# A change to a kernel

A Trainium2 kernel in Tile. Each change is traced through the code before it is run; then its result is given, and at the end why.

## The inputs

From the reference program:

~~~python
D_MODEL = 1024
BATCH = 1
SEQ = 256
DEPTH = 1
GLA_HEADS = 4
GLA_DK = D_MODEL // 2
GLA_DV = D_MODEL
GLA_DKH = GLA_DK // GLA_HEADS
GLA_DVH = GLA_DV // GLA_HEADS
GATE_RANK = 16
GATE_TAU = 16.0
CHUNK = 64
CONV_DIM = D_MODEL
CONV_WIDTH = 3
IN_SIZES = (GLA_DK, GLA_DK, GLA_DV, GATE_RANK, GLA_DV, CONV_DIM, CONV_DIM, CONV_DIM, D_MODEL, D_MODEL)
IN_COLS = sum(IN_SIZES)
IN_SPLITS = tuple(int(s) for s in np.cumsum(IN_SIZES)[:-1])
N_GROUPS = 8
EXPERTS_PER_GROUP = 8
N_EXPERTS = N_GROUPS * EXPERTS_PER_GROUP
TOP_K = 2
D_EXPERT = D_MODEL // 2
MOE_BLOCK = 256
EPS = 1e-6
kernel_name = "hybrid_gla_shortconv_hiermoe_adaln"
_drawn_inputs = setup_inputs
def setup_inputs(seed: int = 0) -> dict:
    key = jax.random.key(seed)
    ks = jax.random.split(key, 24)
    D, L = D_MODEL, DEPTH
    def nrm(k, shape, scale):
        return jax.random.normal(k, shape, jnp.float32) * scale
    return {
        "x": nrm(ks[0], (BATCH, SEQ, D), 1.0),
        "c": nrm(ks[1], (BATCH, D), 1.0),
        "mod_w": nrm(ks[2], (L, D, 6 * D), 0.5 * D ** -0.5),
        "mod_b": nrm(ks[3], (L, 6 * D), 0.02),
        "norm1_g": 1.0 + nrm(ks[4], (L, D), 0.02),
        "w_in": nrm(ks[5], (L, D, IN_COLS), D ** -0.5),
        "gate_w2": nrm(ks[6], (L, GATE_RANK, GLA_DK), GATE_RANK ** -0.5),
        "gate_b": nrm(ks[7], (L, GLA_DK), 0.1),
        "gla_norm_g": 1.0 + nrm(ks[8], (L, GLA_DV), 0.02),
        "conv_w": nrm(ks[9], (L, CONV_WIDTH, CONV_DIM), CONV_WIDTH ** -0.5),
        "w_gla_out": nrm(ks[10], (L, GLA_DV, D), GLA_DV ** -0.5),
        "w_conv_out": nrm(ks[11], (L, CONV_DIM, D), CONV_DIM ** -0.5),
        "w_out": nrm(ks[12], (L, D, D), D ** -0.5),
        "norm2_g": 1.0 + nrm(ks[13], (L, D), 0.02),
        "router_group_w": nrm(ks[14], (L, D, N_GROUPS), D ** -0.5),
        "router_group_b": nrm(ks[15], (L, N_GROUPS), 0.01),
        "router_expert_w": nrm(ks[16], (L, D, N_EXPERTS), D ** -0.5),
        "router_expert_b": nrm(ks[17], (L, N_EXPERTS), 0.01),
        "expert_w1": nrm(ks[18], (L, N_EXPERTS, D, D_EXPERT), D ** -0.5),
        "expert_w3": nrm(ks[19], (L, N_EXPERTS, D, D_EXPERT), D ** -0.5),
        "expert_w2": nrm(ks[20], (L, N_EXPERTS, D_EXPERT, D), D_EXPERT ** -0.5),
        "final_norm_g": 1.0 + nrm(ks[21], (D,), 0.02),
    }
def setup_inputs(seed=0):
    import zlib
    import numpy as np
    out = dict(_drawn_inputs(seed))
    spreads = {}
    factors = {'norm1_g': 5.977,
     'gate_w2': 3.72,
     'gate_b': 8.0,
     'gla_norm_g': 64.0,
     'norm2_g': 24.999,
     'router_group_b': 64.0,
     'router_expert_b': 64.0,
     'final_norm_g': 7.704}
    for name, (base, spread) in spreads.items():
        noise = np.random.default_rng([zlib.crc32(name.encode()), seed]).standard_normal(out[name].shape)
        drawn = base * np.exp(spread * noise) if base else spread * noise
        out[name] = __import__('jax').numpy.asarray(drawn.astype(out[name].dtype))
    for name, factor in factors.items():
        out[name] = (out[name] * factor).astype(out[name].dtype)
    return out
~~~

## The kernel

This version passes the check below. Parts that the changes do not touch are left out, as marked.

~~~python
from contextlib import ExitStack
import concourse.bass as bass
import concourse.tile as tile
from concourse import mybir
from concourse._compat import with_exitstack
F32 = mybir.dt.float32
F32R = mybir.dt.float32r
BF = mybir.dt.bfloat16
I32 = mybir.dt.int32
U32 = mybir.dt.uint32
AF = mybir.ActivationFunctionType
OP = mybir.AluOpType
AX = mybir.AxisListType
D = 1024
KT = 8
TOK = 256
TT = 2
H = 4
NE = 64
CAP = 32
EPG = 4
NGRP = NE // EPG
NU = 12
NOV = 15
LASTC = ((0, 512), (512, 256), (768, 128), (896, 128))
LASTN = (2, 2, 4, 4)
NB = 12
WARM = 4
FAR = 8192.0
START = (2, 2, 0, 2, 8)
XS = 38
MODS = (16, 17, 18, 19, 22, 26, 27, 28, 31, 33, 34, 35, 37, 39, 41, 43, 45, 47, 49, 51, 52, 53, 54, 55, 56, 57, 58,
        59, 60, 61, 62, 63)
LA = 5
SPLIT = ("T6", "T7", "T3")
EPS = 1e-6
CB, CN1, CN2, CGG, CCW, CGB, NCOL = 0, 48, 56, 64, 72, 96, 100
class Halves:
    def __init__(self, *parts):
        self.parts = parts
    def rearrange(self, *a, b):
        self.view = [p.rearrange("p (b k) -> p b k", b=b // 2) for p in self.parts]
        return self
    def __getitem__(self, i):
        return self.view[i[1] // 2][:, i[1] % 2, i[2]]
class Stream:
    def __init__(self, nc, pool, ring, blocks, units):
        self.nc, self.pool, self.ring, self.blocks, self.units = nc, pool, ring, blocks, units
        self.nb, self.at, self.last = 0, {}, {}
        self.tiles, self.tags, self.n = {}, {}, 0
    def bfree(self, i):
        if self.nb < len(self.blocks):
# ... lines 53 to 55 left out
            self.nc.sync.dma_start(self.ring[:, i], src)
            return
        if i // 4 not in self.last:
            self.last[i // 4] = self.units[self.n]
# ... lines 60 to 64 left out
    def block(self, *key):
        return self.ring[:, self.at[key]]
    def bdone(self, *key):
        self.bfree(self.at.pop(key))
    def slot(self, tag):
        if isinstance(tag, Halves):
            return tag
        if isinstance(tag, int):
            return self.ring[:, 4 * tag:4 * tag + 4].rearrange("p a b -> p (a b)")
        return self.pool.tile([128, 4096], F32, name="unit", tag=tag)
    def free(self, tag):
        if self.n == len(self.units):
            return
        key, pieces = self.units[self.n]
        self.n += 1
        t = self.slot(tag)
        self.tiles[key], self.tags[key] = t, tag
        if isinstance(t, Halves):
            for i, p in enumerate(t.parts):
                self.nc.sync.dma_start(p, pieces[0][1][:, 2048 * i:2048 * i + 2048])
            return
        for dst, src in pieces:
            self.nc.sync.dma_start(dst(t), src)
    def done(self, key, keep=False):
        tag = self.tags.pop(key)
        del self.tiles[key]
        if not keep and not isinstance(tag, Halves):
            self.free(tag)
        return tag
@with_exitstack
def trunk_kernel(ctx: ExitStack, tc: tile.TileContext, xT: bass.AP, c: bass.AP, modw: bass.AP,
# ... lines 96 to 99 left out
    V, S, T, G = nc.vector, nc.scalar, nc.tensor, nc.gpsimd
    sm = ctx.enter_context(tc.tile_pool(name="sm", bufs=1))
    big = ctx.enter_context(tc.tile_pool(name="big", bufs=1))
    pm = ctx.enter_context(tc.tile_pool(name="pm", bufs=1, space=bass.MemoryType.PSUM))
    pz_cm = tc.tile_pool(name="pz", bufs=1, space=bass.MemoryType.PSUM)
# ... lines 105 to 108 left out
    def mt(*shape):
        i = mring[rot["m"] % len(mring)]
        rot["m"] += 1
        return pm.tile([128, *(shape or (512,))], F32, name="m", tag=f"M{i}")
    def zt(*shape):
        i = rot["z"] % 4
        rot["z"] += 1
        return pz.tile([128, *(shape or (2, TOK))], F32, name="z", tag=f"Z{i}")
    def bcast_rows(ap, n):
        return bass.AP(tensor=ap.tensor, offset=ap.offset, ap=[[0, 128], [1, n]])
    def fl(t):
        return t.rearrange("p a b -> p (a b)")
    worder = ["v0", "v1", "qk0", "qk1", "r0", "r1", "c0", "c1", "h0", "h1", "b0", "b1",
              "a0", "a1", "g0", "g1", "A0", "A1", "C0", "C1", "O0", "O1"]
# ... lines 123 to 129 left out
    for n, b in enumerate(MODS):
        mod_at.setdefault(b, []).append((4 + n // 4, n % 4))
    blocks = []
    for j in range(len(items) + LA):
        if j < len(items):
            kind, n, i = items[j]
            if kind == "v":
                o = 2 * int(n[1:])
                blocks += [(("m", o, i), modw[o, :, 1024 * i:1024 * i + 1024]),
                           (("m", o + 1, i), modw[o + 1, :, 1024 * i:1024 * i + 1024])]
            blocks.append((("w", n, i), win[wpos[n], :, 1024 * i:1024 * i + 1024]))
        for m, i in mod_at.get(j - LA, ()):
            blocks.append((("m", m, i), modw[m, :, 1024 * i:1024 * i + 1024]))
    units = []
    last = NGRP - 1
    for g in range(NGRP):
        for u in range(NU):
            if g < last or u < KT:
                units.append((("e", g, u), [(lambda t: t, ew[g, u])]))
                continue
            w = 4096 // LASTN[u - KT]
            units.append((("e", g, u), [(lambda t, n=n, w=w: t[:, n * w:n * w + w], el[u - KT, :, n * w:n * w + w])
                                        for n in range(LASTN[u - KT])]))
    ring = big.tile([128, NB, 1024], F32, name="ring", tag="R")
    st = Stream(nc, big, ring, blocks, units)
    def unit(*u):
        return st.tiles[u].rearrange("p (b k) -> p b k", b=4)
    xt = big.tile([128, 4, 1024], F32, name="xt", tag="T5")
    cB, scr = xt[:, 2], xt[:, 3]
    xres = xt[:, 0:2].rearrange("p a (k t) -> p (a k) t", t=TOK)
    e11 = big.tile([128, 4096], F32, name="e11", tag="T11")
    crow = e11[0:1, 3072:4096]
    S.dma_start(crow, bass.AP(tensor=c.tensor, offset=c.offset, ap=[[D, 1], [1, D]]))
    for i in range(2):
        nc.sync.dma_start(xres[:, 4 * i:4 * i + 4], xT[:, 4 * i:4 * i + 4])
    colt = sm.tile([128, NCOL], F32, name="colt")
# ... lines 166 to 171 left out
    gt2 = sm.tile([128, 1024], F32, name="gt")
    wrt = gt2[:, 0:576].rearrange("p (k e) -> p k e", k=KT)
    rbt = gt2[:, 576:648]
    for i in range(NB):
        st.bfree(i)
    G.iota(jp, pattern=[[1, 128]], base=0, channel_multiplier=-1)
    onesb = sm.tile([128, 128], BF, name="onesb")
    V.memset(onesb, 1.0)
    cold = zt(512)
    def start_warm(i):
        for _ in range(START[i]):
            T.matmul(cold, onesb, onesb[:, None, :].to_broadcast([128, 4, 128]), start=True, stop=True)
    start_warm(0)
    onesf = sm.tile([128, 128], F32, name="onesf")
    V.memset(onesf, 1.0)
    epsc = sm.tile([128, 1], F32, name="epsc")
    V.memset(epsc, EPS)
    onec = onesf[:, 0:1]
    ident = sm.tile([128, 128], F32, name="ident")
    V.tensor_scalar(ident, jp, 0.0, None, op0=OP.is_equal)
    cmask = sm.tile([128, 128], I32, name="cmask")
    V.tensor_scalar(cmask, jp, 0.0, None, op0=OP.is_ge)
    V.memset(cmask[0:64, 64:128], 0)
    tri = sm.tile([128, 128], BF, name="tri")
    V.tensor_scalar(tri, jp, 0.0, None, op0=OP.is_gt)
    trif = sm.tile([128, 128], BF, name="trif")
    V.scalar_tensor_tensor(trif, ident, -FAR, tri, op0=OP.mult, op1=OP.add)
    io = sm.tile([128, 128], F32, name="io")
    G.iota(io, pattern=[[1, 128]], base=0, channel_multiplier=0, allow_small_or_imprecise_dtypes=True)
    iof = sm.tile([128, CAP], F32, name="iof")
    V.tensor_scalar(iof, io[:, :CAP], FAR, None, op0=OP.subtract)
    iog = sm.tile([128, NGRP + 4], F32, name="iog")
    G.iota(iog, pattern=[[128, NGRP + 4]], base=0, channel_multiplier=0,
           allow_small_or_imprecise_dtypes=True)
    G.memset(smask, 1.0)
    G.memset(smask.rearrange("p (c t) -> p c t", t=64)[:, :, 0:1], 0.0)
    P1 = sm.tile([128, 2, TT, 128], F32, name="P1")
    G.memset(P1, 0.0)
    for h in range(H):
        G.memset(P1[32 * h:32 * h + 1, h // 2, h % 2], 1.0)
    scr2 = sm.tile([128, 256], F32, name="scr2")
    modc = sm.tile([128, 48], F32, name="modc")
    dum = sm.tile([128, 1], F32, name="dum")
    def mod_blk(i, b):
        V.scalar_tensor_tensor(scr, st.block("m", i, b), 1.0, cB, op0=OP.mult, op1=OP.mult,
                               accum_out=modc[:, 4 * i + b:4 * i + b + 1])
        st.bdone("m", i, b)
    def mod_add(i):
        s = slice(4 * i, 4 * i + 4)
        V.tensor_add(modc[:, s], modc[:, s], colt[:, CB + 4 * i:CB + 4 * i + 4])
    t8 = big.tile([128, 2, 2048], F32, name="t8", tag="T8")
    xnt, hf = (t8[:, i].rearrange("p (k t) -> p k t", k=KT) for i in range(2))
    A1 = sm.tile([128, KT], F32, name="A1")
    hhl = big.tile([128, 2, KT, TOK], F32R, name="hhl", tag="T4")
    hl = (hhl[:, 0], hhl[:, 1])
    b1 = sm.tile([128, KT], F32, name="b1")
    ngb = sm.tile([128, H], F32, name="ngb")
    def xnorm(k):
        V.tensor_mul(xnt[:, k], xres[:, k], rstd1 if k else pr1[:, :TOK])
    def mods(k):
        for i in range(2):
            mod_blk(2 * (k // 4) + i, k % 4)
    def h_mod(k):
        i, b = k // 4, k % 4
        S.activation(A1[:, k:k + 1], modc[:, 8 * i + b:8 * i + b + 1], AF.Identity,
                     scale=colt[:, CN1 + k:CN1 + k + 1], bias=b1[:, k:k + 1])
        sh = modc[:, 8 * i + 4 + b:8 * i + 5 + b]
        S.activation(sh, sh, AF.Identity, bias=colt[:, CB + 8 * i + 4 + b:CB + 8 * i + 5 + b])
        S.activation(hf[:, k], xnt[:, k], AF.Identity, scale=A1[:, k:k + 1], bias=sh)
        S.copy(hl[0][:, k], hf[:, k])
    def h_lo(k):
        V.tensor_sub(hl[1][:, k], hf[:, k], hl[0][:, k].bitcast(F32))
    for i in range(2):
        ps = mt()
        T.matmul(ps, onesf[0:1, :], crow[:, 512 * i:512 * i + 512], start=True, stop=True)
        S.activation(cB[:, 512 * i:512 * i + 512], ps, AF.Silu)
    V.tensor_mul(xnt[:, 0:4], xres[:, 0:4], xres[:, 0:4])
# ... lines 249 to 251 left out
    for i in range(2):
        V.tensor_scalar(b1[:, 4 * i:4 * i + 4], colt[:, CB + 8 * i:CB + 8 * i + 4], 1.0, None, op0=OP.add)
    V.tensor_mul(b1, b1, colt[:, CN1:CN1 + 8])
    V.tensor_scalar(ngb, colt[:, CGB:CGB + H], -1.0, None, op0=OP.mult)
    V.tensor_add(xnt[:, 4:6], xnt[:, 4:6], xnt[:, 6:8])
    ps = mt(2, 256)
    for k in (0, 1, 4, 5):
        if k % 4 == 0:
            start_warm(1 + k // 4)
        for tt in range(TT):
            T.matmul(ps[:, tt, 0:1], xnt[:, k, 128 * tt:128 * tt + 128], onec, start=(k == 0 and tt == 0),
                     stop=(k == 5), skip_group_check=True)
    start_warm(3)
    rc = sm.tile([128, TT], F32, name="rc")
    S.activation(rc, ps[:, :, 0], AF.Sqrt, bias=epsc, scale=1.0 / D)
    mods(0)
    V.reciprocal(rc, rc)
    pr1 = mt()
    for tt in range(TT):
        T.transpose(pr1[:, 128 * tt:128 * tt + 128], rc[:, tt:tt + 1].to_broadcast([128, 128]), ident)
    start_warm(4)
    rstd1 = scr2
    xnorm(0)
    spt = [big.tile([128, 2, 2, 1024], F32R, name="sp", tag=t) for t in SPLIT]
    def sp_slot(b):
        p = b // 2
        return p % 3 if p <= XS else (p - XS - 1) % 2
    def sp(b):
        return spt[sp_slot(b)][:, b % 2]
    def split_h(b):
        if b >= len(items):
            return
        kind, n, i = items[b]
        S.copy(sp(b)[:, 0], st.block("w", n, i))
    def split_l(b):
        if b >= len(items):
            return
        kind, n, i = items[b]
        t = sp(b)
        V.tensor_sub(t[:, 1], st.block("w", n, i), t[:, 0].bitcast(F32))
        st.bdone("w", n, i)
    PASSES = ((0, 0), (0, 1), (1, 0))
    def mm_blk(b, ps, rhs, k0=0, k1=KT, clear=True):
        t = sp(b).rearrange("p s (k m) -> p s k m", k=KT)
        for k in range(k0, k1):
            for n, (ws, rs) in enumerate(PASSES):
                T.matmul(ps, t[:, ws, k], rhs[rs][:, k], start=(clear and k == 0 and n == 0),
                         stop=(k == KT - 1 and n == 2), skip_group_check=True)
    def mm_qk(b, kk):
        t = sp(b).rearrange("p s (h m) -> p s h m", h=2 * H)
        for n, (ws, rs) in enumerate(PASSES):
            for h in range(2 * H):
                pb = (pq, pk)[h // H][h % H // 2]
                T.matmul(pb[:, h % 2], t[:, ws, h], hl[rs][:, kk],
                         start=(kk == 0 and h % 2 == 0 and n == 0),
                         stop=(kk == KT - 1 and h % 2 == 1 and n == 2), skip_group_check=True)
    def mm_v(b, kk, pv):
        t = sp(b)
        for n, (ws, rs) in enumerate(PASSES):
            for tt in range(TT):
                for hh in range(2):
                    T.matmul(pv[tt][hh], hl[rs][:, kk, 128 * tt:128 * tt + 128],
                             t[:, ws, 512 * hh:512 * hh + 512],
                             start=(kk == 0 and n == 0), stop=(kk == 7 and n == 2))
    def prep(b):
        k = b // 2
        split_h(b)
        if b % 2 == 0:
            if k > 0:
                mods(k)
            h_mod(k)
            if k > 0:
                split_l(b - 1)
                if k < KT - 1:
                    xnorm(k + 1)
            h_lo(k)
            split_l(b)
            if k == 0:
                S.copy(rstd1, pr1[:, :TOK])
                xnorm(1)
    def small_loads():
        S.dma_start(wgt, wgd)
        S.dma_start(gw2t, gw2)
    def late_loads():
        S.dma_start(wrt, wr)
        S.dma_start(rbt, bcast_rows(rb, 72))
    L = {}
    t9 = big.tile([128, 4, 1024], F32, name="t9", tag="T9")
    gb = big.tile([128, 4, H, TOK], F32, name="gb", tag="T10")
    la, bb, eb, enb = (t9[:, i].rearrange("p (h t) -> p h t", h=H) for i in range(4))
    L["sr"], L["osq"] = (t9[:, 2 * i:2 * i + 2].rearrange("p a (k t) -> p (a k) t", t=TOK) for i in range(2))
    L["v"] = t8[:, 0].rearrange("p (t d) -> p t d", t=2)
    L["o"] = gb[:, 2:4].rearrange("p a h t -> p (a h) t")
    ekb, qt, kt_, ks = (gb[:, i] for i in range(4))
    decay = sm.tile([128, H, 4], F32, name="decay")
    b4 = bb.rearrange("p h (c t) -> p (h c) t", t=64)
    def gate0():
        ps = zt(512)
        for k in range(KT):
            j = k % 4
            T.matmul(ps[32 * j:32 * j + 32, :TOK], wgt[:, k], hf[:, k], start=(k < 4), stop=(k >= 4))
        L["pg"] = ps
    def gate0b():
        S.copy(gdt, L["pg"][:, :TOK])
    def gate1(i):
        ps = zt()
        for j in range(2):
            h = 2 * i + j
            T.matmul(ps[:, j], gw2t[:, 128 * h:128 * h + 128], gdt, start=True, stop=True)
        L["pg", i] = ps
        rot["z"] += i
    def gate_abs():
        for h in range(H):
            S.activation(bb[:, h], L["pg", h // 2][:, h % 2], AF.Abs, bias=colt[:, CGB + h:CGB + h + 1])
    def gate_min():
        for h in range(H):
            S.activation(la[:, h], L["pg", h // 2][:, h % 2], AF.Relu, bias=ngb[:, h:h + 1], scale=-1.0)
    def gate2():
        S.activation(bb, bb, AF.Exp, scale=-1.0)
    def gate3():
        S.activation(bb, bb, AF.Ln, bias=onec)
    def gate4():
        V.tensor_add(la, la, bb)
        V.tensor_tensor_scan(fl(bb), smask, fl(la), 0.0, op0=OP.mult, op1=OP.add)
    def gate5():
        S.activation(eb, bb, AF.Exp, scale=-1.0 / 16)
    def gate6():
        V.tensor_sub(ekb.rearrange("p h (c t) -> p (h c) t", t=64),
                     b4[:, :, 63:64].to_broadcast([128, 16, 64]), b4)
    def gate7():
        V.tensor_copy(decay, eb.rearrange("p h (c t) -> p h c t", t=64)[:, :, :, 63])
    def gate8():
        S.activation(enb, bb, AF.Exp, scale=1.0 / 16)
        S.activation(ekb, ekb, AF.Exp, scale=-1.0 / 16)
    def gla_setup():
        g2 = big.tile([128, 4, 1024], F32, name="gc", tag="T11")
        L["kst"] = g2[:, 0].rearrange("p (t d) -> p t d", t=2)
        L["at"] = g2[:, 1].rearrange("p (t h i) -> p t h i", t=2, h=H)
        for ch, i in ((1, 2), (2, 3), (3, 0)):
            L["S", ch] = g2[:, i].rearrange("p (h d) -> p h d", h=H)
        G.memset(g2[:, 1], 0.0)
    def gla_kst():
        L["pk"] = []
        for tt in range(TT):
            ps = mt(H, 128)
            for h in range(H):
                T.transpose(ps[:, h], ks[:, h, 128 * tt:128 * tt + 128], ident)
            L["pk"].append(ps)
    def gla_kst2():
        for tt in range(TT):
            S.copy(L["kst"][:, tt], fl(L["pk"][tt]))
    def gla_attn():
        L["pa"] = []
        for tt in range(TT):
            s = slice(128 * tt, 128 * tt + 128)
            ps = mt(H, 128)
            for h in range(H):
                T.matmul(ps[:, h], kt_[:, h, s], qt[:, h, s], start=True, stop=True)
            L["pa"].append(ps)
    def gla_attn2(tt):
        V.copy_predicated(L["at"][:, tt], cmask[:, None, :].to_broadcast([128, H, 128]), L["pa"][tt])
    def gla_state(*chs):
        for ch in chs:
            L["ps", ch] = [mt(2, 256) for _ in range(2)]
        for h in range(H):
            for ch in chs:
                tt, r = ch // 2, slice(64 * (ch % 2), 64 * (ch % 2) + 64)
                T.matmul(L["ps", ch][h // 2][:, h % 2], L["kst"][r, tt, 128 * h:128 * h + 128],
                         L["v"][r, tt, 256 * h:256 * h + 256], start=True, stop=True)
    def gla_state2(ch):
        new = L["S", ch + 1]
        for h in range(H):
            if ch == 0:
                S.copy(new[:, h], L["ps", ch][h // 2][:, h % 2])
            else:
                V.scalar_tensor_tensor(new[:, h], L["S", ch][:, h], decay[:, h, ch:ch + 1],
                                       L["ps", ch][h // 2][:, h % 2], op0=OP.mult, op1=OP.add)
    def gla_o(h):
        ps = mt(2, TOK)
        vt = L["v"]
        for a in range(2):
            f = 256 * h + 128 * a
            for tt in range(TT):
                s = slice(128 * tt, 128 * tt + 128)
                T.matmul(ps[:, a, s], vt[:, tt, f:f + 128], L["at"][:, tt, h],
                         start=(a == 0 and tt == 0), stop=False, skip_group_check=True)
            for ch in range(1, 4):
                s = slice(64 * ch, 64 * ch + 64)
                T.matmul(ps[:, a, s], L["S", ch][:, h, 128 * a:128 * a + 128], qt[:, h, s],
                         start=False, stop=(a == 1 and ch == 3), skip_group_check=True)
        L["po", h] = ps
    def gla_o2(h):
        S.copy(L["o"][:, 2 * h:2 * h + 2], L["po", h])
        S.activation(L["osq"][:, 2 * h:2 * h + 2], L["po", h], AF.Square)
    def gla_ss():
        ps = mt()
        for a in range(2):
            for h in range(H):
                T.matmul(ps[32 * h:32 * h + 32, :TOK], onesf[:, :32], L["osq"][:, 2 * h + a],
                         start=(a == 0), stop=(a == 1))
        L["pr"] = ps
    def gla_ss2():
        S.activation(scr2, L["pr"][:, :TOK], AF.Sqrt, bias=epsc, scale=1.0 / 256)
    def gla_ss3():
        V.reciprocal(scr2, scr2)
    def gla_ss4():
        L["rso"] = []
        for h in range(H):
            if h % 2 == 0:
                L["rso"].append(mt(2, TOK))
            T.matmul(L["rso"][h // 2][:, h % 2], P1[:, h // 2, h % 2], scr2, start=True, stop=True)
    def o_norm(h):
        oT = L["o"]
        o = oT[:, 2 * h:2 * h + 2]
        V.tensor_mul(o, o, L["rso"][h // 2][:, h % 2:h % 2 + 1].to_broadcast([128, 2, TOK]))
        for k in (2 * h, 2 * h + 1):
            V.scalar_tensor_tensor(oT[:, k], oT[:, k], colt[:, CGG + k:CGG + k + 1], L["sr"][:, k],
                                   op0=OP.mult, op1=OP.mult)
    def put_h(dst, x, s):
        S.copy(dst[:, 0, s], x)
    def put_l(dst, x, s):
        V.tensor_sub(dst[:, 1, s], x, dst[:, 0, s].bitcast(F32))
    def o_split(h, f):
        if f is put_h and h == 0:
            L["ohl"] = big.tile([128, 2, KT, TOK], F32R, name="ohl", tag="T11")
        f(L["ohl"], L["o"][:, 2 * h:2 * h + 2], slice(2 * h, 2 * h + 2))
    def conv_tap0(s):
        for k in range(s.start, s.stop):
            S.activation(cu1[:, k], cu0[:, k], AF.Identity, scale=colt[:, CCW + 16 + k:CCW + 17 + k])
    def conv_taps(s):
        for k in range(s.start, s.stop):
            u, t = cu0[:, k], cu1[:, k]
            for j in (1, 0):
                d = 2 - j
                V.scalar_tensor_tensor(t[:, d:], u[:, :TOK - d], colt[:, CCW + 8 * j + k:CCW + 8 * j + k + 1],
                                       t[:, d:], op0=OP.mult, op1=OP.add)
    todo = {}
    def at(i, f, *a):
        todo.setdefault(i, []).append((f, a))
    def first(i, f, *a):
        todo.setdefault((i, "first"), []).append((f, a))
    def pre(i, f, *a):
        todo.setdefault((i, "pre"), []).append((f, a))
    at(8, small_loads)
    at(14, late_loads)
    first(15, lambda: v_evac())
    at(16, gate0)
    first(17, gate0b)
    at(17, gate1, 0)
    at(17, gate1, 1)
    first(18, gate_abs)
    pre(18, gate_min)
    first(19, gate2)
    first(20, gate3)
    at(20, gate4)
    at(21, gate6)
    first(22, gate5)
    first(23, gate8)
    at(23, gate7)
    at(23, lambda: k_evac(0))
    at(24, lambda: k_evac(1))
    at(25, lambda: q_evac())
    at(25, gla_setup)
    at(40, st.free, "T12")
    at(27, gla_kst)
    at(28, gla_attn)
    first(28, gla_kst2)
    pre(29, gla_attn2, 0)
    pre(29, gla_attn2, 1)
    at(29, gla_state, 0, 1)
    first(30, gla_state2, 0)
    pre(30, gla_state2, 1)
    at(31, gla_state, 2)
    pre(32, gla_state2, 2)
    at(33, gla_o, 0)
    at(33, gla_o, 1)
    first(34, gla_o2, 0)
    first(34, gla_o2, 1)
    at(34, gla_o, 2)
    at(34, gla_o, 3)
    first(35, gla_o2, 2)
    first(35, gla_o2, 3)
    at(36, gla_ss)
    first(37, gla_ss2)
    pre(38, gla_ss3)
    at(39, gla_ss4)
    for h in range(H):
        at(40 + 2 * h, o_norm, h)
        at(42 + 2 * h, o_split, h, put_h)
        at(43 + 2 * h, o_split, h, put_l)
    for b, ms in mod_at.items():
        for m, i in ms:
            at(b, mod_blk, m, i)
            if i == 3:
                at(b, mod_add, m)
    A2 = sm.tile([128, KT], F32, name="A2")
    B2 = modc[:, 24:32]
    rconst = sm.tile([128, 72], F32, name="rconst")
    ssq = sm.tile([128, TT, 5], F32, name="ssq")
    r8 = xt[:, 1]
    def pre_router():
        V.scalar_tensor_tensor(A2, modc[:, 32:40], 1.0, colt[:, CN2:CN2 + 8], op0=OP.add, op1=OP.mult)
        ps = mt()
        for k in range(KT):
            T.matmul(ps[:, :72], B2[:, k:k + 1].to_broadcast([128, 128]), wrt[:, k],
                     start=(k == 0), stop=(k == KT - 1))
        V.tensor_add(rconst, ps[:, :72], rbt)
        V.tensor_mul(wrt, wrt, A2[:, :, None].to_broadcast([128, KT, 72]))
        S.activation(dum, epsc, AF.Sqrt)
    at(74, pre_router)
    def x1_out(k, ps):
        V.scalar_tensor_tensor(xres[:, k], ps, modc[:, 16 + k:17 + k], xres[:, k], op0=OP.mult, op1=OP.add)
    def x1_logits(k, pt):
        for tt in range(TT):
            T.transpose(pt(tt), xres[:, k, 128 * tt:128 * tt + 128], ident)
        for tt in range(TT):
            s = slice(128 * tt, 128 * tt + 128)
            T.matmul(L["pl"][:, tt, :72], xres[:, k, s], wrt[:, k], start=(k == 0 and tt == 0),
                     stop=(k == 7), skip_group_check=True)
    def x1_stats(q):
        pt = mt(TT, 2, 128)
        for j in range(2):
            x1_logits(2 * q + j, lambda tt: pt[:, tt, j])
        for tt in range(TT):
            S.activation(scr2, fl(pt[:, tt]), AF.Square, accum_out=ssq[:, tt, q:q + 1])
        acc4 = L["acc"].rearrange("p t (q d) -> p t q d", q=4)
        S.copy(acc4[:, :, q], pt.rearrange("p t j d -> p t (j d)"))
    def x1_stat(k):
        pt = [mt(128) for _ in range(TT)]
        x1_logits(k, lambda tt: pt[tt])
        c = slice(128 * k, 128 * k + 128)
        V.tensor_copy(L["acc"][:, 1, c], pt[1])
        S.activation(scr2[:, 0:128], pt[0], AF.Square, accum_out=ssq[:, 0, k - 3:k - 2])
        V.scalar_tensor_tensor(scr2[:, 128:256], L["acc"][:, 1, c], 1.0, L["acc"][:, 1, c], op0=OP.mult, op1=OP.mult,
                               accum_out=ssq[:, 1, k - 3:k - 2])
        S.copy(L["acc"][:, 0, c], pt[0])
    pv = [[zt(512) for _ in range(2)] for _ in range(TT)]
    pk, pq = ([pm.tile([128, 2, TOK], F32, name="m", tag=f"M{2 * j + i}") for i in range(2)] for j in range(2))
    ps = None
    cu0 = hf
    cu1 = gb[:, 0:2].rearrange("p a h t -> p (a h) t")
    def c_evac(s, ps):
        S.copy(cu0[:, s], ps)
    def q_evac():
        for j in range(2):
            V.scalar_tensor_tensor(qt[:, 2 * j:2 * j + 2], pq[j], 128.0 ** -0.5, eb[:, 2 * j:2 * j + 2],
                                   op0=OP.mult, op1=OP.mult)
    def k_evac(j):
        s = slice(2 * j, 2 * j + 2)
        V.tensor_mul(ks[:, s], pk[j], ekb[:, s])
        V.tensor_mul(kt_[:, s], pk[j], enb[:, s])
    def b_evac(q, ps):
        if q == 0:
            L["chl"] = big.tile([128, 2, KT, TOK], F32R, name="chl", tag="T9")
        x = cu1[:, 2 * q:2 * q + 2]
        V.tensor_mul(x, x, ps)
    def b_high(q):
        s = slice(2 * q, 2 * q + 2)
        put_h(L["chl"], cu1[:, s], s)
    def b_low(q):
        s = slice(2 * q, 2 * q + 2)
        put_l(L["chl"], cu1[:, s], s)
        if q == 3:
            st.free("T10")
    def v_evac():
        for hh in range(2):
            for tt in range(TT):
                (V.tensor_copy if tt else S.copy)(L["v"][:, tt, 512 * hh:512 * hh + 512], pv[tt][hh])
    def r_evac(q, ps):
        S.activation(L["sr"][:, 2 * q:2 * q + 2], ps, AF.Silu)
    def evac(b, kind, n, i, ps):
        if kind in ("v", "qk"):
            return
        if n == "O1" and i >= 2:
            x1_out(4 + i, ps[i - 2][:, 0])
            at(b + 1, x1_stat, 4 + i)
            return
        half = int(n[1:])
        q = 2 * half + i // 2
        s = slice(2 * q, 2 * q + 2)
        if i % 2 == 0:
            return
        if kind == "r":
            pre(b, r_evac, q, ps)
        elif kind == "c":
            pre(b, c_evac, s, ps)
        elif kind == "h":
            V.tensor_mul(cu0[:, s], cu0[:, s], ps)
            at(b + 1, conv_tap0, s)
            at(b + 2, conv_taps, s)
        elif kind == "b":
            pre(b + 4, b_evac, q, ps)
            at(b + 5, b_high, q)
            at(b + 6, b_low, q)
        elif kind in "ag":
            if kind == "a" and q == 0:
                L["sg"] = big.tile([128, 2, KT, TOK], F32, name="sg", tag="T8")
            S.activation(L["sg"][:, 0 if kind == "a" else 1, s], ps, AF.Sigmoid)
        elif kind == "A":
            V.tensor_mul(L["sg"][:, 0, s], L["sg"][:, 0, s], ps)
            if q == 3:
                st.free("T11")
        elif kind == "C":
            if q == 0:
                L["yhl"] = big.tile([128, 2, KT, TOK], F32R, name="yhl", tag="T4")
            y, t = L["sg"][:, 0, s], L["sg"][:, 1, s]
            V.tensor_mul(t, t, ps)
            V.tensor_add(y, y, t)
            put_h(L["yhl"], y, s)
            if q < 3:
                at(b + 1, put_l, L["yhl"], y, s)
            else:
                put_l(L["yhl"], y, s)
                at(b, st.free, "T9")
# ... lines 666 to 670 left out
    def o_setup():
        wk = big.tile([128, 2, TT, D], F32, name="wk", tag="T8")
        L["acc"], L["sum"] = wk[:, 0], wk[:, 1]
        st.free(Halves(xt[:, 2:4].rearrange("p a b -> p (a b)"), wk[:, 1].rearrange("p a b -> p (a b)")))
        L["pl"] = mt(2, 128)
        mring.remove((rot["m"] - 1) % 4)
        rot["m"] = 0
    def run(b):
        for f, a in todo.pop(b, []):
            f(*a)
# ... lines 681 to 685 left out
    for b in range(LA, nb):
        if items[b][0] not in ("v", "qk"):
            ahead.setdefault(b - (LA if b // 2 <= XS + 2 else LA - 2), []).append(b)
    for b, (kind, n, i) in enumerate(items):
        if i % 2 == 0 and kind not in ("v", "qk"):
            ps = (zt(), zt()) if n == "O1" and i == 2 else zt()
        nxts = ahead.get(b, ())
        early = b + LA < nb and items[b + LA][0] in ("v", "qk")
        run((b, "first"))
        if early:
            prep(b + LA)
# ... lines 697 to 700 left out
        if pend:
            evac(b, *pend)
        run((b, "pre"))
        for nxt in nxts:
            split_l(nxt)
# ... lines 706 to 708 left out
        elif kind == "qk":
            mm_qk(b, b // 2)
        else:
            rhs = {"A": "ohl", "C": "chl", "O": "yhl"}.get(kind)
            rhs = hl if rhs is None else (L[rhs][:, 0], L[rhs][:, 1])
            if n == "O0" and i == 0:
                mm_blk(b, ps[:, 0], rhs, 0, 6)
                mm_blk(b + 1, ps[:, 1], rhs, 0, 6, clear=False)
                mm_blk(b, ps[:, 0], rhs, 6, 8)
            elif n == "O0" and i == 1:
                mm_blk(b, ps[:, 1], rhs, 6, 8)
            elif n == "O1" and i >= 2:
                mm_blk(b, ps[i - 2][:, 0], rhs)
            else:
                mm_blk(b, ps[:, i % 2], rhs)
        pend = (kind, n, i, ps)
        if b % 2 and all(sp_slot(a) != sp_slot(b) for a in range(b + 1, nb)):
            st.free(SPLIT[sp_slot(b)])
    st.free("T4")
# ... lines 728 to 732 left out
    rs = sm.tile([128, 4], F32, name="rs")
    std = sm.tile([128, TT], F32, name="std")
    pl = L["pl"]
    V.tensor_reduce(rs[:, 2:4], ssq, axis=AX.X, op=OP.add)
    S.activation(std, rs[:, 2:4], AF.Sqrt, bias=epsc, scale=1.0 / D)
    o = [0]
    def scratch(*shape):
        n = 1
        for d in shape:
            n *= d
        t = r8[:, o[0]:o[0] + n]
        o[0] += n
        assert o[0] <= 1024
        if len(shape) == 2:
            t = t.rearrange("p (a b) -> p a b", a=shape[0])
        return t
    lg = scratch(2, 72)
    gm, gi = scratch(2, 8), scratch(2, 8).bitcast(U32)
    off8, lm = scratch(2, 8), scratch(2, 64)
    em, ei = scratch(2, 8), scratch(2, 8).bitcast(U32)
    OO = sm.tile([128, 2, 2, 64], BF, name="OO")
# ... lines 754 to 761 left out
    def keep_warm(n):
        for _ in range(n):
            T.matmul(warm, ident, xres[:, 0:2].rearrange("p k t -> p (k t)"), start=True, stop=True)
    warm = zt(512)
    rank = sm.tile([128, 2, 2], F32, name="rank")
    dst = sm.tile([128, 2, 2], F32, name="dst")
    dov = sm.tile([128, 2, 2], F32, name="dov")
    wt = sm.tile([128, 2, 2], F32, name="wt")
    dg = sm.tile([128, 4, NGRP], F32, name="dg")
    dgo = sm.tile([128, 4, 4], F32, name="dgo")
    ebi = sm.tile([128, 3, 16], I32, name="ebi")
    for tt in range(TT):
        V.scalar_tensor_tensor(lg[:, tt], rconst, std[:, tt:tt + 1], pl[:, tt, :72], op0=OP.mult, op1=OP.add)
    V.reciprocal(rs[:, 0:2], std)
    for tt in range(TT):
        V.max(gm[:, tt], lg[:, tt, :8])
    for tt in range(TT):
        V.max_index(gi[:, tt], gm[:, tt], lg[:, tt, :8])
    for tt in range(TT):
# ... lines 781 to 785 left out
    for tt in range(TT):
        V.max(em[:, tt], lm[:, tt])
    for tt in range(TT):
# ... lines 789 to 793 left out
    for tt in range(TT):
# ... lines 795 to 800 left out
    def places():
        V.tensor_scalar(dst, ei[:, :, 0:2], float(CAP), None, op0=OP.mult)
        for tt in range(TT):
            for k in range(2):
                V.scalar_tensor_tensor(prr[:, tt, k], pc[:, tt], FAR, OO[:, tt, k], op0=OP.add, op1=OP.mult,
                                       accum_out=rank[:, tt, k:k + 1])
        V.tensor_add(dst, dst, rank)
        V.tensor_scalar(big8, rank, float(CAP), 8192.0, op0=OP.is_ge, op1=OP.mult)
        V.tensor_add(dst, dst, big8)
        S.copy(cnt, pc[:, 2])
    pz_cm.__exit__(None, None, None)
    pa = ctx.enter_context(tc.tile_pool(name="pa", bufs=2, space=bass.MemoryType.PSUM))
# ... lines 813 to 817 left out
        for tt in range(TT):
# ... lines 819 to 823 left out
        for tt in range(TT):
# ... lines 825 to 827 left out
        for tt in range(TT):
            V.tensor_scalar(wt[:, tt], pw[:, tt], rs[:, 2 + tt:3 + tt], zz[:, tt, 0:1], op0=OP.mult, op1=OP.mult)
    def overflow_tables():
        V.tensor_scalar(xb, cnt, float(CAP), None, op0=OP.is_gt)
# ... lines 832 to 839 left out
        V.scalar_tensor_tensor(dov, ovs, float(CAP), rank, op0=OP.mult, op1=OP.add)
        V.tensor_scalar(big8, rank, float(CAP), 8192.0, op0=OP.is_lt, op1=OP.mult)
# ... lines 842 to 849 left out
        V.tensor_reduce(ef, cmp, axis=AX.X, op=OP.add)
# ... lines 851 to 856 left out
    X = {}
    def slots(key, d, i):
        for k in range(2):
            for tt in range(TT):
                V.tensor_scalar(P1[:, k, tt], io, d[:, 2 * tt + k, i:i + 1], None, op0=OP.is_equal)
        V.tensor_add(Pm, P1[:, 0], P1[:, 1])
    def gather_part(xg, i, split=False):
        if split:
            ps = [mt(128) for _ in range(2)]
# ... lines 866 to 878 left out
    def gather(key, i):
        X[key] = X["xg"][i % 2]
        for q in range(4):
            gather_part(X[key], q)
    def slot_weights(key):
        for tt in range(TT):
            V.tensor_scalar(P1[:, 1, tt], P1[:, 1, tt], wt[:, tt, 1:2], None, op0=OP.mult)
            V.scalar_tensor_tensor(P1[:, 0, tt], P1[:, 0, tt], wt[:, tt, 0:1], P1[:, 1, tt],
                                   op0=OP.mult, op1=OP.add)
        ps = mt(TT, 128)
        for tt in range(TT):
            T.transpose(ps[:, tt], P1[:, 0, tt], ident)
        pwt = sm.tile([128, TT, 128], F32, name="pwt", bufs=2)
        S.copy(pwt, ps)
        X["w", key] = pwt
    def tile_mm(ps, lhsT, w, first, last):
        for hh in range(2):
            for j in range(EPG):
                T.matmul(ps[32 * j:32 * j + 32, 512 * hh:512 * hh + 512], lhsT[:, 32 * j:32 * j + 32],
                         w[:, j, 512 * hh:512 * hh + 512], start=first, stop=last)
    def l1_unit(ps, key, u, w):
        tile_mm(ps, X[key][:, u], w, u == 0, u == KT - 1)
    def act(ps):
        S.activation(gt, ps[:, 0:512], AF.Silu)
        V.tensor_mul(gt, gt, ps[:, 512:1024])
        p = mt(4, 128)
        for f in range(4):
            T.transpose(p[:, f], gt[:, 128 * f:128 * f + 128], ident)
        S.copy(gT, p)
    def l2_unit(ps, f, w):
        tile_mm(ps, gT[:, f], w, f == 0, f == 3)
    def evac_y(ps, c0=0, c1=D):
        V.tensor_mul(X["y"][:, c0:c1], ps[:, c0:c1], X["g2r"][:, c0:c1])
    def combine(key, c0=0, c1=D):
        pwt = X["w", key]
        for c in range(c0, c1, 512):
            w = min(512, c1 - c)
            s = slice(c, c + w)
            for tt in range(TT):
                ps = mt()
                T.matmul(ps[:, :w], pwt[:, tt], X["y"][:, s], start=True, stop=True)
                if key == 0:
                    V.tensor_copy(total[:, tt, s], ps[:, :w])
                else:
                    V.tensor_add(total[:, tt, s], total[:, tt, s], ps[:, :w])
# ... lines 924 to 929 left out
    def after_start():
        V.tensor_sub(dg, dst.rearrange("p t k -> p (t k)")[:, :, None].to_broadcast([128, 4, NGRP]),
                     iog[:, None, 0:NGRP].to_broadcast([128, 4, NGRP]))
        for k in range(2):
            for tt in range(TT):
                V.tensor_scalar(P1[:, k, tt], io, dst[:, tt, k:k + 1], None, op0=OP.is_equal)
        weights()
        S.activation(dum, epsc, AF.Silu)
    def gate2_rows():
        for hh in range(2):
            p = mt(4, 128)
            for k in range(4):
                cc = 40 + 4 * hh + k
                T.transpose(p[:, k], modc[:, cc:cc + 1].to_broadcast([128, 128]), ident)
            S.copy(X["g2r"][:, 512 * hh:512 * hh + 512], fl(p))
    def overflow(tag):
        n = nc.values_load(ebi[0:1, 0, 15:16], min_val=0, max_val=NOV)
        rows = ew.rearrange("g u p (j d) -> (g u p) j d", j=EPG)
        with tc.If(n > 0):
            for og in range(4):
                with tc.If(n > 4 * og):
# ... lines 951 to 956 left out
                    def load(u):
                        t = st.slot(tag).rearrange("p (j d) -> p j d", j=EPG)
                        for j in range(EPG):
                            hi, lo = regs[min(j, nb - 1)]
                            G.dma_start(t[:, j:j + 1], rows[bass.ds(hi * (NU * 128) + u * 128, 128),
                                                                 bass.ds(lo, 1)])
                        return t
# ... lines 964 to 966 left out
                    ps = pa.tile([128, D], F32, name="a")
# ... lines 968 to 970 left out
                    ps = pa.tile([128, D], F32, name="a")
# ... lines 972 to 975 left out
    OVG = NGRP - 3
    fgr = acc[:, 0]
    sq = acc[:, 1]
    def final_gain():
        for hh in range(2):
            p = mt()
            T.matmul(p, onesf[0:1, :], sq[0:1, 512 * hh:512 * hh + 512], start=True, stop=True)
            S.copy(fgr[:, 512 * hh:512 * hh + 512], p)
    def next_inputs(g):
        slots(g, dg, g)
        gather(g, g)
        slot_weights(g)
    for g in range(NGRP):
# ... lines 989 to 994 left out
        ps = pa.tile([128, D], F32, name="a")
# ... lines 996 to 1016 left out
        ps = pa.tile([128, D], F32, name="a")
# ... lines 1018 to 1029 left out
    def last_mm(c0, cw, w, f):
        for j in range(EPG):
            T.matmul(ps[32 * j:32 * j + 32, c0:c0 + cw], gT[:, f, 32 * j:32 * j + 32], w[:, j],
                     start=(f == 0), stop=(f == 3), skip_group_check=True)
    def last_part(n, tail=False):
        c0, cw = LASTC[n]
        evac_y(ps, c0, c0 + cw)
        combine(last, c0, c0 + cw)
        for tt in range(TT):
            a = total[:, tt, c0:c0 + cw]
            if tail and tt == 1:
                V.scalar_tensor_tensor(sq[:, c0:c0 + cw], a, 1.0, a, op0=OP.mult, op1=OP.mult,
                                       accum_out=ssq[:, tt, n:n + 1])
            else:
                S.activation(sq[:, c0:c0 + cw], a, AF.Square, accum_out=ssq[:, tt, n:n + 1])
    def last_weigh(n):
        c0, cw = LASTC[n]
        V.tensor_mul(total[:, :, c0:c0 + cw], total[:, :, c0:c0 + cw], fgr[:, None, c0:c0 + cw].to_broadcast([128, TT, cw]))
# ... lines 1048 to 1075 left out
    for tt in range(TT):
        V.tensor_scalar(total[:, tt, hi], total[:, tt, hi], rs[:, tt:tt + 1], None, op0=OP.mult)
        nc.sync.dma_start(out[128 * tt:128 * tt + 128, hi], total[:, tt, hi])
_INS = ["xT", "c", "modw", "cols", "win", "wgd", "gw2", "wr", "rb", "fg", "ew", "el"]
def layouts(inp):
    import numpy as np
    a = {k: np.asarray(v) for k, v in inp.items()}
    def col(v):
        return v.reshape(-1, 128).T
    def fm(w):
        return w.reshape(KT, 128, 4, 128).transpose(1, 2, 0, 3).reshape(128, 4096)
# ... lines 1087 to 1110 left out
    return {
# ... lines 1112 to 1115 left out
        "gw2": np.tile(np.pad(a["gate_w2"][0], ((0, 16), (0, 0))), (4, 1)),
# ... lines 1117 to 1120 left out
def kernel(**inputs):
# ... lines 1122 to 1126 left out
    for name, a in layouts(inputs).items():
        a = np.ascontiguousarray(a)
        arrays[f"in_{name}_dram"] = a
        args[name] = nc.dram_tensor(f"in_{name}_dram", a.shape, mybir.dt.from_np(a.dtype), kind="ExternalInput").ap()
    res = nc.dram_tensor("out_0_dram", (TOK, D), F32, kind="ExternalOutput").ap()
# ... lines 1132 to 1136 left out
~~~

## The check

Each version is built for the chip and then run in the instruction-level simulator with its race detector on. The run must end, and the outputs must be finite and agree with the reference within bounds. A version can fail by a data race, a semaphore race, a deadlock, NaN or inf, wrong values, a read of memory that it has not written, or a refusal by the build. The simulator fills memory that was never written with NaN and refuses most reads of bytes that still belong to an earlier tile. Tile gives a tile its slot at its first write; tiles of one tag take their slots in the order in which the code first writes them, while other ready work may be reordered; a deadlock over slots is found when the kernel is built.

## Change 1, to the kernel above

~~~diff
--- before.py
+++ after.py
@@ -191,7 +191,6 @@
     V.tensor_scalar(ident, jp, 0.0, None, op0=OP.is_equal)
     cmask = sm.tile([128, 128], I32, name="cmask")
     V.tensor_scalar(cmask, jp, 0.0, None, op0=OP.is_ge)
-    V.memset(cmask[0:64, 64:128], 0)
     tri = sm.tile([128, 128], BF, name="tri")
     V.tensor_scalar(tri, jp, 0.0, None, op0=OP.is_gt)
     trif = sm.tile([128, 128], BF, name="trif")
@@ -338,13 +337,17 @@
     L = {}
     t9 = big.tile([128, 4, 1024], F32, name="t9", tag="T9")
     gb = big.tile([128, 4, H, TOK], F32, name="gb", tag="T10")
-    la, bb, eb, enb = (t9[:, i].rearrange("p (h t) -> p h t", h=H) for i in range(4))
+    la, bb, eq, ek = (t9[:, i].rearrange("p (h t) -> p h t", h=H) for i in range(4))
     L["sr"], L["osq"] = (t9[:, 2 * i:2 * i + 2].rearrange("p a (k t) -> p (a k) t", t=TOK) for i in range(2))
     L["v"] = t8[:, 0].rearrange("p (t d) -> p t d", t=2)
     L["o"] = gb[:, 2:4].rearrange("p a h t -> p (a h) t")
-    ekb, qt, kt_, ks = (gb[:, i] for i in range(4))
-    decay = sm.tile([128, H, 4], F32, name="decay")
-    b4 = bb.rearrange("p h (c t) -> p (h c) t", t=64)
+    wE, qx, kx = gb[:, 0, 0:2].rearrange("p h t -> p (h t)"), gb[:, 1], gb[:, 3]
+    wE = wE.rearrange("p (a t) -> p a t", t=64)
+    kd, qd = (gb[:, 2].rearrange("p h t -> p (h t)")[:, 512 * i:512 * i + 512].rearrange("p (h t) -> p h t", h=H)
+              for i in range(2))
+    decay = sm.tile([128, 2, H], F32, name="decay")
+    def half(t, c):
+        return t.rearrange("p h (a c t) -> p (h a) c t", c=2, t=64)[:, :, c]
     def gate0():
         ps = zt(512)
         for k in range(KT):
@@ -374,71 +377,43 @@
         V.tensor_add(la, la, bb)
         V.tensor_tensor_scan(fl(bb), smask, fl(la), 0.0, op0=OP.mult, op1=OP.add)
     def gate5():
-        S.activation(eb, bb, AF.Exp, scale=-1.0 / 16)
+        V.tensor_sub(wE, half(bb, 0)[:, :, 63:64].to_broadcast([128, 8, 64]), half(bb, 0))
     def gate6():
-        V.tensor_sub(ekb.rearrange("p h (c t) -> p (h c) t", t=64),
-                     b4[:, :, 63:64].to_broadcast([128, 16, 64]), b4)
-    def gate7():
-        V.tensor_copy(decay, eb.rearrange("p h (c t) -> p h c t", t=64)[:, :, :, 63])
-    def gate8():
-        S.activation(enb, bb, AF.Exp, scale=1.0 / 16)
-        S.activation(ekb, ekb, AF.Exp, scale=-1.0 / 16)
+        for d, sg in ((ek, -1.0), (eq, 1.0)):
+            S.activation(half(d, 0), wE, AF.Exp, scale=sg / 16)
+            S.activation(half(d, 1), half(bb, 1), AF.Exp, scale=-sg / 16)
+        for c in range(2):
+            S.activation(decay[:, c], bb[:, :, 64 * c + 127], AF.Exp, scale=-1.0 / 16)
     def gla_setup():
         g2 = big.tile([128, 4, 1024], F32, name="gc", tag="T11")
-        L["kst"] = g2[:, 0].rearrange("p (t d) -> p t d", t=2)
-        L["at"] = g2[:, 1].rearrange("p (t h i) -> p t h i", t=2, h=H)
-        for ch, i in ((1, 2), (2, 3), (3, 0)):
-            L["S", ch] = g2[:, i].rearrange("p (h d) -> p h d", h=H)
-        G.memset(g2[:, 1], 0.0)
-    def gla_kst():
-        L["pk"] = []
-        for tt in range(TT):
+        L["at0"] = g2[:, 0].rearrange("p (h i) -> p h i", h=H)
+        L["at1"] = g2[:, 1, 0:512].rearrange("p (h i) -> p h i", h=H)
+        G.memset(L["at0"][:, :, 0:128], 0.0)
+        G.memset(L["at1"], 0.0)
+    def gla_far():
+        for d, x, c, o in ((kd, kx, 0, 0), (qd, qx, 1, 128)):
+            V.tensor_mul(d, x[:, :, o:o + 128], decay[:, c, :, None].to_broadcast([128, H, 128]))
+    def gla_attn():
+        L["pa"] = []
+        a, b = slice(0, 128), slice(128, 256)
+        for k, q in ((kx[:, :, a], qx[:, :, a]), (kx[:, :, b], qx[:, :, b]), (kd, qd)):
             ps = mt(H, 128)
             for h in range(H):
-                T.transpose(ps[:, h], ks[:, h, 128 * tt:128 * tt + 128], ident)
-            L["pk"].append(ps)
-    def gla_kst2():
-        for tt in range(TT):
-            S.copy(L["kst"][:, tt], fl(L["pk"][tt]))
-    def gla_attn():
-        L["pa"] = []
-        for tt in range(TT):
-            s = slice(128 * tt, 128 * tt + 128)
-            ps = mt(H, 128)
-            for h in range(H):
-                T.matmul(ps[:, h], kt_[:, h, s], qt[:, h, s], start=True, stop=True)
+                T.matmul(ps[:, h], k[:, h], q[:, h], start=True, stop=True)
             L["pa"].append(ps)
-    def gla_attn2(tt):
-        V.copy_predicated(L["at"][:, tt], cmask[:, None, :].to_broadcast([128, H, 128]), L["pa"][tt])
-    def gla_state(*chs):
-        for ch in chs:
-            L["ps", ch] = [mt(2, 256) for _ in range(2)]
-        for h in range(H):
-            for ch in chs:
-                tt, r = ch // 2, slice(64 * (ch % 2), 64 * (ch % 2) + 64)
-                T.matmul(L["ps", ch][h // 2][:, h % 2], L["kst"][r, tt, 128 * h:128 * h + 128],
-                         L["v"][r, tt, 256 * h:256 * h + 256], start=True, stop=True)
-    def gla_state2(ch):
-        new = L["S", ch + 1]
-        for h in range(H):
-            if ch == 0:
-                S.copy(new[:, h], L["ps", ch][h // 2][:, h % 2])
-            else:
-                V.scalar_tensor_tensor(new[:, h], L["S", ch][:, h], decay[:, h, ch:ch + 1],
-                                       L["ps", ch][h // 2][:, h % 2], op0=OP.mult, op1=OP.add)
+    def gla_near(tt):
+        V.copy_predicated((L["at0"][:, :, 0:128], L["at1"])[tt], cmask[:, None, :].to_broadcast([128, H, 128]),
+                          L["pa"][tt])
+    def gla_cross():
+        S.copy(L["at0"][:, :, 128:256], L["pa"][2])
     def gla_o(h):
         ps = mt(2, TOK)
         vt = L["v"]
         for a in range(2):
             f = 256 * h + 128 * a
-            for tt in range(TT):
-                s = slice(128 * tt, 128 * tt + 128)
-                T.matmul(ps[:, a, s], vt[:, tt, f:f + 128], L["at"][:, tt, h],
-                         start=(a == 0 and tt == 0), stop=False, skip_group_check=True)
-            for ch in range(1, 4):
-                s = slice(64 * ch, 64 * ch + 64)
-                T.matmul(ps[:, a, s], L["S", ch][:, h, 128 * a:128 * a + 128], qt[:, h, s],
-                         start=False, stop=(a == 1 and ch == 3), skip_group_check=True)
+            T.matmul(ps[:, a], vt[:, 0, f:f + 128], L["at0"][:, h], start=(a == 0), stop=False, skip_group_check=True)
+            T.matmul(ps[:, a, 128:256], vt[:, 1, f:f + 128], L["at1"][:, h], start=False, stop=(a == 1),
+                     skip_group_check=True)
         L["po", h] = ps
     def gla_o2(h):
         S.copy(L["o"][:, 2 * h:2 * h + 2], L["po", h])
@@ -504,25 +479,18 @@
     first(19, gate2)
     first(20, gate3)
     at(20, gate4)
-    at(21, gate6)
-    first(22, gate5)
-    first(23, gate8)
-    at(23, gate7)
+    at(21, gate5)
+    first(22, gate6)
     at(23, lambda: k_evac(0))
     at(24, lambda: k_evac(1))
     at(25, lambda: q_evac())
     at(25, gla_setup)
+    at(26, gla_far)
     at(40, st.free, "T12")
-    at(27, gla_kst)
-    at(28, gla_attn)
-    first(28, gla_kst2)
-    pre(29, gla_attn2, 0)
-    pre(29, gla_attn2, 1)
-    at(29, gla_state, 0, 1)
-    first(30, gla_state2, 0)
-    pre(30, gla_state2, 1)
-    at(31, gla_state, 2)
-    pre(32, gla_state2, 2)
+    at(27, gla_attn)
+    first(28, gla_cross)
+    pre(29, gla_near, 0)
+    pre(29, gla_near, 1)
     at(33, gla_o, 0)
     at(33, gla_o, 1)
     first(34, gla_o2, 0)
@@ -594,12 +562,11 @@
         S.copy(cu0[:, s], ps)
     def q_evac():
         for j in range(2):
-            V.scalar_tensor_tensor(qt[:, 2 * j:2 * j + 2], pq[j], 128.0 ** -0.5, eb[:, 2 * j:2 * j + 2],
+            V.scalar_tensor_tensor(qx[:, 2 * j:2 * j + 2], pq[j], 128.0 ** -0.5, eq[:, 2 * j:2 * j + 2],
                                    op0=OP.mult, op1=OP.mult)
     def k_evac(j):
         s = slice(2 * j, 2 * j + 2)
-        V.tensor_mul(ks[:, s], pk[j], ekb[:, s])
-        V.tensor_mul(kt_[:, s], pk[j], enb[:, s])
+        V.tensor_mul(kx[:, s], pk[j], ek[:, s])
     def b_evac(q, ps):
         if q == 0:
             L["chl"] = big.tile([128, 2, KT, TOK], F32R, name="chl", tag="T9")
~~~

### Trace

1. The hunks, in order.
- H1 drops `V.memset(cmask[0:64, 64:128], 0)`; `cmask` becomes the full 128×128 causal mask.
- H2 renames `t9[:, 2:4]` to `eq`, `ek`; in `gb` (T10) it defines `wE` (slab 0, 512 floats), `qx` (slab 1), `kd`/`qd` (halves of slab 2), `kx` (slab 3); `decay` becomes [128,2,4]; adds `half`.
- H3 rewrites `gate5`, `gate6`, `gla_setup` (T11), `gla_attn` (three `mt` tiles) and `gla_o`; adds `gla_far`, `gla_near`, `gla_cross`; removes the state recursion.
- reschedules steps 21 to 32.
- H5 points `q_evac` and `k_evac` at the new names.

2. What `bb` holds. `smask` is 1 except at every 64th element, so the scan `fl(bb)` is a cumulative sum restarting each 64 tokens. Call it B, the sum of softplus values, and the decay over a span is exp(−B/16). Chunks: 0 = tokens 0–63, 1 = 64–127, 2 = 128–191, 3 = 192–255. `half(t, c)` has shape [128, (h a)=8, 64], where a is the 128-token tile and c the half within it.

3. Factors in `gate5`/`gate6`. `wE = B[63 of half 0] − B(half 0)` ≥ 0, shape [128,8,64], matching the 512 floats of `gb[:, 0, 0:2]`. For `ek` (sg = −1): half 0 gets exp(−wE/16), half 1 gets exp(+B/16). For `eq` (sg = +1): half 0 gets exp(+wE/16), half 1 gets exp(−B/16). With G the cumulative sum over the tile and m its token 63, wE = G_m − G on half 0 and B = G − G_m on half 1. So ek = exp((G_j − G_m)/16) and eq = exp((G_m − G_i)/16) on both halves, and the product is exp(−(G_i − G_j)/16). The within-tile algebra is right for j ≤ i, which agrees with H1's full mask.

4. Cross block: keys of tile 0, queries of tile 1. The required decay runs from j to token 127, then from 128 to i. `kx` on tile 0 is k·exp((G_j − G_63)/16); reaching 127 needs exp(−(G_127 − G_63)/16) = exp(−bb[127]/16). `qx` on tile 1 is q·exp((G_191 − G_i)/16) in tile-1 terms; removing the midpoint needs exp(−bb[191]/16). `decay[:, c]` reads `bb[:, :, 64 * c + 127]`: c=0 gives 127, c=1 gives 191. `gla_far` pairs (kd, kx, c=0, o=0) and (qd, qx, c=1, o=128). Both indices match.

5. Can the unmasked product overflow? `gla_attn` multiplies all 128 keys by all 128 queries before masking. The worst anticausal entry is key 127 against query 0: exp(B_chunk1/16)·exp((B_chunk0 − B[0])/16), the decay sum over about 127 tokens. The passing code's worst entry was exp(+B/16) over 64 tokens times at most 1. fp32 overflows near e^88.7.
 Magnitudes: h has spread about 5.977·√(1.25) ≈ 6.7, taking `c` through Silu as a scale spread of some 0.3–0.5, so 6.3–6.7. The rank-16 projection has the same spread, and `gate_w2` is 0.25·3.72 per entry, so the gate logit has spread about 6.5·3.72 ≈ 24 for a typical channel. Column norms over 16 entries vary; the largest of 512 is about 1.55 times typical, spread about 37. softplus(−x) then averages 0.4·σ: about 9.6 typical, 15 worst. Divided by 16 that is 0.6 and 0.93 per token. Over 64 tokens: 38 typical, about 60 worst, plus a fluctuation of √64·0.58·37/16 ≈ 11, so 70–80 at the extreme; each single factor stays finite, consistent with the passing code. Over 127 tokens: 76 typical and about 118 for the worst channels. |k| ≈ 6.5 and |q|·128^−0.5 ≈ 0.6 add about 1.4 to the exponent. A channel passes 88 once its rate exceeds about 0.69 per token, a norm only 1.15 times typical, which about a fifth of the 128 channels per head reach. The products pass fp32's range with mixed signs, so the float32 values that reach PSUM can be ±inf or NaN. `L["pa"][0]` and `L["pa"][1]` therefore hold non-finite values in the anticausal corner.

6. Do those values reach the output? `gla_near` uses `V.copy_predicated` with `cmask`; `jp` is column − partition, so the mask is 1 where query ≥ key, with keys on partitions (`k[:, h]` is lhsT). Masked entries are not copied and keep the zeros from `G.memset(L["at0"][:, :, 0:128], 0.0)` and `G.memset(L["at1"], 0.0)`. Causal entries with both tokens in one half multiply a large factor by a small one, each finite. The output path is closed by the predicate, but the non-finite values exist in the matmul's PSUM output and are the whole-tile input of `copy_predicated`. Whether a masked NaN is tolerated by a checker, the Trainium skill does not say; the failure class covers NaN met on the way.

7. Cross block range. `kd` = k·exp((G_j − G_127)/16) and `qd` = q·exp(−G_i/16) are bounded by |k| and |q|; decay ≥ e^−80 or so stays representable. `pa[2]` is finite, and `gla_cross` copies it unmasked.

8. First writers. `wE` is written at 21 and read at 22. `eq`, `ek`, `decay` are fully written at first(22). `kx` at 23 and 24, `qx` at 25, `kd`/`qd` at 26, all before `gla_attn` at 27. `at0[:, :, 128:256]` is written by `gla_cross` at 28. `L["o"]` (`gb[:, 2:4]`) overwrites `kd`, `qd`, `kx` at 34, after their last reads; Tile tracks these through the one tile.

9. PSUM ring. `rot["m"]` stands at 4 after the two `cB` tiles, the norm tile and `pr1`. `pk` uses M0/M1 and `pq` M2/M3, all read by step 25. With a four-entry ring `gla_attn` takes M0–M2, read at 28 and 29; `gla_o` takes M3, M0 at 33, then M1, M2 at 34 after `gla_o2` of heads 0 and 1. `gla_ss` takes M3, `rso` M0 and M1. No tile is reallocated ahead of its reader. The `mring` definition is left out.

10. `gla_o` accumulation. a=0: `start=True` clears the bank's bits and writes columns 0–255; the second matmul adds on 128–255. a=1 without start: columns 256–511 have clear bits and are overwritten, then 384–511 accumulate. The Trainium skill, PSUM — Partial Sum Buffer, gives this idiom for groups on disjoint columns. Values are right.

11. Legality. GpSimd memsets target SBUF; each VectorE op has at most one PSUM input; the `decay` activation reads a strided [128,4] SBUF view. `decay` shrinks, so space does not grow.

12. Weighing. The algebra, first writes and ring order hold. The one fault is step 5: overflow in the unmasked within-tile matmul is close to certain for these input factors. It is masked before the output, so a pass is possible if only final values are examined, closed by the `copy_predicated` line. The forecast is that inf/NaN from `T.matmul(ps[:, h], k[:, h], q[:, h], ...)` is met first.

Verdict before the run: it produces NaN or inf (chance of passing: 36 in 100).

### Result

The version produced NaN or inf.

~~~text
NonfiniteError: m_997 has 21 nan elements, 0.03204345703125%
~~~

## Trying a fix

Step 5 found this fault. The tile `m_997`, whose 21 NaN elements make 0.03204345703125 percent of 65536, has the 128×512 size of `L["pa"][0]` or `L["pa"][1]`. The repair leaves out the corner of late-half keys against early-half queries, in both the product and its copy.

~~~diff
--- before.py
+++ after.py
@@ -397,12 +397,14 @@
         L["pa"] = []
         a, b = slice(0, 128), slice(128, 256)
-        for k, q in ((kx[:, :, a], qx[:, :, a]), (kx[:, :, b], qx[:, :, b]), (kd, qd)):
+        for k, q, n in ((kx[:, :, a], qx[:, :, a], 64), (kx[:, :, b], qx[:, :, b], 64), (kd, qd, 128)):
             ps = mt(H, 128)
             for h in range(H):
-                T.matmul(ps[:, h], k[:, h], q[:, h], start=True, stop=True)
+                T.matmul(ps[0:n, h, 0:64], k[:, h, 0:n], q[:, h, 0:64], start=True, stop=True)
+                T.matmul(ps[:, h, 64:128], k[:, h], q[:, h, 64:128], start=True, stop=True)
             L["pa"].append(ps)
     def gla_near(tt):
-        V.copy_predicated((L["at0"][:, :, 0:128], L["at1"])[tt], cmask[:, None, :].to_broadcast([128, H, 128]),
-                          L["pa"][tt])
+        d, x = (L["at0"][:, :, 0:128], L["at1"])[tt], L["pa"][tt]
+        for n, s in ((64, slice(0, 64)), (128, slice(64, 128))):
+            V.copy_predicated(d[0:n, :, s], cmask[0:n, None, s].to_broadcast([n, H, 64]), x[0:n, :, s])
     def gla_cross():
         S.copy(L["at0"][:, :, 128:256], L["pa"][2])
~~~

Every remaining anticausal product lies inside one 64-token half, with the exponent range of the passing kernel; early keys against late queries only decay. The corner is neither computed nor read, and `at0` and `at1` keep their memset zeros there. Two closed matmuls per head share a bank without accumulating, so clearing written bits costs no data. Tiles and space are unchanged. The remaining risks are a single factor near the fp32 limit and the partial-partition copy. Chance of passing: 86 in 100.

The patched version passed the check.

The pass confirms that forming and reading only the remaining blocks clears the NaN and keeps the outputs within bounds; the patched version was not run on a chip. It does not show which of the two within-tile tiles held the NaN, and the matmul hunks and the copy hunk were not tested apart. The fault is cured. Given up are the single whole-tile matmul and copy; the `kd`×`qd` product is split too, without need.

## Why change 1 failed

The deciding rule comes from the message: NaN in an intermediate tile fails the run when an instruction such as `copy_predicated` reads it, masked or not. The passing kernel's `kt_`×`qt` matmul was also unmasked, but `eb` ≤ 1 capped its exponent at 64 tokens.

By the code, `cmask` is 0 throughout the overflowing quadrant, so the values never reach `gla_o`. Likely only the checker objects (chip not run).

The trace in hindsight. Step 5 decided it. Its magnitudes were estimates from the input scales; the message shows only a count of NaN elements and confirms no rate.

One false detail, in step 8: `L["o"]` "overwrites `kd`, `qd`, `kx` at 34". Heads 0 and 1 write slab 2 (`kd`, `qd`) at 34; heads 2 and 3 write slab 3 (`kx`) at 35. This is harmless.

The failing result settles the doubt of steps 6 and 12: a masked NaN is not tolerated. Step 9 rested on the left-out `mring` definition, and step 2 on the left-out shape of `smask`; the patched version, which leaves both as they were, passed.

To carry over. When a change widens the span of a factored decay (exp(+x) on one operand, exp(−x) on the other) and masks only after the matmul, bound the exponent of the masked-out entries too, above all where both factors can exceed 1, against fp32's limit near e^88.7.
